# A change to a kernel

A Trainium2 kernel in raw Bass. Each change is traced through the code before it is run; then its result is given, and at the end why.

## The inputs

From the reference program:

~~~python
D_MODEL = 2048
BATCH = 1
SEQ = 256
DEPTH = 1
HEAD_DIM = 128
A_Q_HEADS = 8
A_KV_HEADS = 2
A_WINDOW = 128
A_BLOCK = 128
B_HEADS = 8
GRID_W = 64
B_WIN_R = 8
B_WIN_C = 16
B_QBLK_R = 8
B_QBLK_C = 16
D_FF = 5632
MACARON_W = 0.5
RMS_EPS = 1e-6
NEG_INF = -1e30
A_Q_W = A_Q_HEADS * HEAD_DIM
A_KV_W = A_KV_HEADS * HEAD_DIM
B_W = B_HEADS * HEAD_DIM
IN_PROJ_W = A_Q_W + 2 * A_KV_W + 3 * B_W + 2 * D_MODEL
kernel_name = "hybrid_window_gqa_natten2d_macaron"
_drawn_inputs = setup_inputs
def setup_inputs(seed: int = 0) -> dict:
    key = jax.random.key(seed)
    ks = jax.random.split(key, 20)
    f32 = jnp.float32
    def w(k, shape, fan_in):
        return jax.random.normal(k, shape, f32) * (fan_in ** -0.5)
    def gain(k):
        return 1.0 + 0.05 * jax.random.normal(k, (DEPTH, D_MODEL), f32)
    return {
        "x": jax.random.normal(ks[0], (BATCH, SEQ, D_MODEL), f32),
        "ffn1_pre_g": gain(ks[1]),
        "ffn1_w_in": w(ks[2], (DEPTH, D_MODEL, 2 * D_FF), D_MODEL),
        "ffn1_w_out": w(ks[3], (DEPTH, D_FF, D_MODEL), D_FF),
        "ffn1_post_g": gain(ks[4]),
        "mix_pre_g": gain(ks[5]),
        "w_in": w(ks[6], (DEPTH, D_MODEL, IN_PROJ_W), D_MODEL),
        "b_gate": 0.01 * jax.random.normal(ks[7], (DEPTH, 2 * D_MODEL), f32),
        "sink_a": jax.random.normal(ks[8], (DEPTH, A_Q_HEADS), f32),
        "rpb_b": 0.02 * jax.random.normal(ks[9], (DEPTH, B_HEADS, 2 * B_WIN_R - 1, 2 * B_WIN_C - 1), f32),
        "w_up_a": w(ks[10], (DEPTH, A_Q_W, D_MODEL), A_Q_W),
        "w_up_b": w(ks[11], (DEPTH, B_W, D_MODEL), B_W),
        "w_out": w(ks[12], (DEPTH, D_MODEL, D_MODEL), D_MODEL),
        "mix_post_g": gain(ks[13]),
        "ffn2_pre_g": gain(ks[14]),
        "ffn2_w_in": w(ks[15], (DEPTH, D_MODEL, 2 * D_FF), D_MODEL),
        "ffn2_w_out": w(ks[16], (DEPTH, D_FF, D_MODEL), D_FF),
        "ffn2_post_g": gain(ks[17]),
    }
def setup_inputs(seed=0):
    import zlib
    import numpy as np
    out = dict(_drawn_inputs(seed))
    spreads = {}
    factors = {'b_gate': 8.0, 'rpb_b': 6.602, 'ffn2_post_g': 3.582}
    for name, (base, spread) in spreads.items():
        noise = np.random.default_rng([zlib.crc32(name.encode()), seed]).standard_normal(out[name].shape)
        drawn = base * np.exp(spread * noise) if base else spread * noise
        out[name] = __import__('jax').numpy.asarray(drawn.astype(out[name].dtype))
    for name, factor in factors.items():
        out[name] = (out[name] * factor).astype(out[name].dtype)
    return out
~~~

## The kernel

This version passes the check below. Parts that the changes do not touch are left out, as marked.

~~~python
import concourse.bass as bass
from concourse import mybir
import numpy as np
F32 = mybir.dt.float32
F32R = mybir.dt.float32r
ALU = mybir.AluOpType
ACT = mybir.ActivationFunctionType
AX = mybir.AxisListType
P = 128
SEQ = 256
TT = SEQ // P
D = 2048
DC = D // P
DFF = 5632
FC = DFF // P
NB = 512
QK_BLOCKS = 9
# ... lines 18 to 35 left out
OUT_S = 4
S_OPS = 8
def out_order(pair):
    a, b = [[(side, k) for k in range(2 * OUT_S, FC, 2)] for side in range(2)]
# ... lines 40 to 43 left out
def placed(order):
    places, op, piece = [], 0, 0
    for side, k in order:
        places.append((side, k, op, piece))
        op, piece = (op + S_OPS, piece + 2) if side == 2 else (op + 2, piece + 1)
    return places
OUT_PLACES = [placed(out_order(pair)) for pair in range(2)]
PAIR_OPS = 2 * FC + 4 * OUT_S
PAIR_PIECES = FC
SUMS_DONE = [max(o + S_OPS for side, k, o, p in places if side == 2) for places in OUT_PLACES]
A_DONE = [max(o + (S_OPS if side == 2 else 2) for side, k, o, p in places if side != 1) for places in OUT_PLACES]
OUT_DONE = [A_DONE[0], PAIR_OPS, PAIR_OPS + A_DONE[1], 2 * PAIR_OPS]
FOLD_AT = [SUMS_DONE[pair] + 8 for pair in range(2)]
EVAC_AT = [FOLD_AT[0] + 4, A_DONE[1] + 8]
FFN_IN_BLOCKS = 2 * DFF // NB
# ... lines 59 to 65 stand in the diff
GATE_OPS = 12
MIXED_OPS = 28
LOOP_OPS = GATE_OPS + MIXED_OPS
LOOP_PIECES = 12
# ... lines 70 to 91 stand in the diff
C_GATE = C_QKV + QK_BLOCKS * DC
C_UP = C_GATE + GATE_BLOCKS * DC
C_WOUT = C_UP + OUT_BLOCKS * 2 * A_Q
C_F2IN = C_WOUT + OUT_BLOCKS * DC
C_F2OUT = C_F2IN + IN_OPS
C_END = C_F2OUT + 2 * PAIR_OPS
B_F1IN = 0
# ... lines 99 to 121 left out
def chunks_through(b):
    if b == B_QKV:
        return C_QKV + DC + SKEW
    if b in (B_WOUT, B_WOUT + 1):
        return C_WOUT + len(CROSSED) - 4 * (B_WOUT + 1 - b)
    for first_b, c, ends in ((B_F2OUT, C_F2OUT, OUT_DONE), (B_F1OUT, C_F1OUT, OUT_DONE), (B_F2IN, C_F2IN, IN_DONE),
                             (B_F1IN, C_F1IN, IN_DONE)):
        if first_b <= b < first_b + len(ends):
            return c + ends[b - first_b]
    for first_b, first_c, chunks in ((B_WOUT, C_WOUT, DC), (B_UP, C_UP, 8), (B_QKV, C_QKV, DC)):
        if b >= first_b:
            return first_c + (b - first_b + 1) * chunks
P_F1OUT = IN_PIECES
P_QKV = P_F1OUT + 2 * PAIR_PIECES
# ... lines 136 to 143 stand in the diff
    for c, first in ((C_F2OUT, P_F2OUT), (C_F1OUT, P_F1OUT)):
        if first <= piece < first + 2 * PAIR_PIECES:
            pair, p = divmod(piece - first, PAIR_PIECES)
            side, k, o, at = [x for x in OUT_PLACES[pair] if x[3] <= p][-1]
            return c + pair * PAIR_OPS + o + (4 if side == 2 else 2)
    for c, first in ((C_F2IN, P_F2IN), (C_F1IN, 0)):
        if first <= piece < first + IN_PIECES:
            return c + IN_ENDS[piece - first]
    return C_QKV + 2 * (piece - P_QKV) + 2
def supers_through(piece):
    count = 0
    for first in (P_F1OUT, P_F2OUT):
        for pair in range(2):
            count += sum(side == 2 and first + pair * PAIR_PIECES + p <= piece for side, k, o, p in OUT_PLACES[pair])
# ... lines 158 to 160 left out
def in_second_ring(c):
    return any(n - WS <= c < n or n + WS <= c < n + 2 * WS for n in (C_QKV, C_F2IN))
def slots_of(c):
    return 2 * WS if any(n - WS <= c < n + 2 * WS for n in (C_QKV, C_F2IN)) else WS
def roots_through(norm, t=0):
# ... lines 166 to 170 left out
def layer_kernel(nc, x, ffn1_pre_g, ffn1_w_in, ffn1_w_out, ffn1_post_g, mix_pre_g, w_in, b_gate,
# ... lines 172 to 175 left out
    with ctx:
# ... lines 177 to 185 left out
        XH, o_xh = place("XH", [P, DC, SEQ], F32R)
        XL, o_xl = place("XL", [P, DC, SEQ], F32R)
        MH, o_m = place("MH", [P, FC, SEQ], F32R)
        ML, _ = place("ML", [P, FC, SEQ], F32R)
        raw, _ = place("raw", [P, RAW, 2, NB], F32)
        WH, _ = place("WH", [P, WS, NB], F32R)
        WL, _ = place("WL", [P, WS, NB], F32R)
# ... lines 193 to 209 left out
        QT, _ = place("QT", [P, 26, SEQ], F32, o); o += 26 * SEQ * 4
        V, _ = place("V", [P, TT, 10 * HD], F32, o); o += TT * 10 * HD * 4
# ... lines 212 to 214 left out
        YH, _ = place("YH", [P, 8, 2, SEQ], F32R, o); o += 8 * 2 * SEQ * 4
# ... lines 216 to 220 left out
        EH, _ = place("EH", [P, WS, NB], F32R, o_m)
        EL, _ = place("EL", [P, WS, NB], F32R, o_m + FC * SEQ * 4)
# ... lines 223 to 230 left out
        Z, _ = place("Z", [P, TT, NB], F32, o_yl)
        Y, _ = place("Y", [P, TT, NB], F32, o_yl + 4096)
# ... lines 233 to 237 left out
        SL, _ = place("SL", [P, 4, NB], F32, o_left)
        SR, _ = place("SR", [P, 4, NB], F32, o_left + FC * SEQ * 4)
        TX, _ = place("TX", [P, 4, NB], F32, o_yl + 8192)
# ... lines 241 to 288 left out
        hi_ready, lo_ready, chunk_done = sem("hi_ready"), sem("lo_ready"), sem("chunk_done")
# ... lines 290 to 297 left out
        m_ready, mt_hi, mt_lo = map(sem, ["m_ready", "mt_hi", "mt_lo"])
# ... lines 299 to 313 left out
        def _(sp):
# ... lines 315 to 335 left out
            def load(chunk, weights, first, chunks, block, more=0, units=None, di=0, at=0, z=Z, y=Y, gap=4):
                for k in range(0, chunks, 2):
                    if units is not None and k == at:
                        store_blocks(z, units, di)
                    if units is not None and k == at + gap:
                        fetch_blocks(y, units, di)
                    piece = piece_of(chunk + k)
                    if piece >= RAW:
                        sp.wait_ge(lo_ready, ops_through(piece - RAW) + more)
                    src = weights[bass.ds(block, 1), first + k:first + k + 2, :, :].rearrange("b c p n -> p (b c) n")
                    sp.dma_start(raw[:, piece % RAW, :, :], src).then_inc(raw_landed[piece % RAW], 16)
# ... lines 347 to 354 left out
            def load_piece(piece, weights, block, k):
                sp.wait_ge(lo_ready, ops_through(piece - RAW))
# ... lines 357 to 360 left out
            def load_out(c_out, weights, units):
                for pair in range(2):
                    first = piece_of(c_out) + pair * PAIR_PIECES
                    for side, k, o, p in OUT_PLACES[pair]:
                        if pair == 0 and p == 8:
                            store_blocks(Z, units, 0)
                        if pair == 0 and p == 10:
                            fetch_blocks(Y, units, 0)
                        if side == 2:
                            load_piece(first + p, weights, 2 * pair, k)
                            load_piece(first + p + 1, weights, 2 * pair + 1, k)
                        else:
                            load_piece(first + p, weights, 2 * pair + side, k)
            def enter(n, c0, weights, other, units):
                load(c0, weights, 0, SKEW, 0)
                load(c0 + SKEW, weights, 0, SKEW, other)
                load(c0 + DC, weights, SKEW, 2, 0)
                store_blocks(Z, units, 0)
                load(c0 + DC + 2, weights, SKEW + 2, 2, 0)
                store_second(n)
                fetch_blocks(Y, units, 0)
                fetch_second(n)
                load(c0 + DC + 4, weights, SKEW + 4, 4, 0)
                load(c0 + DC + SKEW, weights, SKEW, SKEW, other)
            def load_part(piece, weights, block, k, di=0):
                sp.wait_ge(lo_ready, ops_through(piece - RAW) + LOOP_OPS * di)
                src = weights[bass.ds(block, 1), k:k + 2, :, :].rearrange("b c p n -> p (b c) n")
                sp.dma_start(raw[:, piece % RAW, :, :], src).then_inc(raw_landed[piece % RAW], 16)
            def load_sums(c, weights, block, part, di=0):
                sp.wait_ge(lo_ready, c - 4 + LOOP_OPS * di)
                half = part % 2 * 2
                src = weights[bass.ds(block + part // 2 * PAIRS, 1), half:half + 2, :, :].rearrange("b c p n -> p (b c) n")
                sp.dma_start((SL, SR)[part // 2][:, half:half + 2, :], src).then_inc(sums_landed, 16)
            def load_mixed(piece, weights, block, units, di=0):
                for j in range(6):
                    if j == 1:
                        store_blocks(Z, units, di)
                    if j == 3:
                        fetch_blocks(Y, units, di)
                    load_part(piece + j, weights, block, 4 + 2 * j, di)
            def ffn(c_in, c_out, wi, wo, z0, begun=0):
                if begun:
                    load(c_in + begun, wi, begun - DC, 2 * DC - begun, PAIRS)
                else:
                    enter(2, c_in, wi, PAIRS, z0)
                piece = piece_of(c_in)
                for j in range(8):
                    load_part(piece + O_GATE1 // 2 + j, wi, 1, 2 * j)
                    if 2 <= j < 6:
                        load_sums(c_in + O_GATE1, wi, 2, j - 2)
                for j in range(2):
                    load_part(piece + P_LOOP - 8 + j, wi, 1 + PAIRS, 2 * j)
                load_mixed(piece + P_LOOP - 6, wi, 1 + PAIRS, z0 + 1)
                with sp.Fori(0, LOOPS) as i:
                    for j in range(6):
                        load_part(piece + P_LOOP + j, wi, i + 2, 4 + 2 * j, i)
                        if j >= 2:
# ... lines 418 to 427 stand in the diff
                sp.dma_start(xT[:, c:c + k, :], x_turned[c // 2, :, 0:k, :]).then_inc(xT_landed[i], 16)
            def load_chunk(c):
                done = raw_landed[c // 2] if c % 2 else even_landed[c // 2]
                sp.dma_start(raw[:, c // 2, c % 2, :], W1I[0, c, :, :]).then_inc(done, 16)
            load_xT(0)
            load_chunk(0)
            load_chunk(1)
# ... lines 435 to 437 left out
            for c in range(4, 8, 2):
                load_xT(c // 2 + 1)
                load(C_F1IN + c, W1I, c, 2, 0)
            for c in range(8, 12, 2):
                load_xT(c // 2 + 1)
            load(C_F1IN + 8, W1I, 8, 4, 0)
            for c in range(12, DC, 2):
                load_xT(c // 2 + 1)
            for j in range(2):
                sp.dma_start(h[:, :, j * NB:(j + 1) * NB], x_tiles[:, :, j * NB:(j + 1) * NB]).then_inc(x_landed[j], 16)
                load(C_F1IN + 12 + 2 * j, W1I, 12 + 2 * j, 2, 0)
            for j in range(2, 4):
                sp.dma_start(h[:, :, j * NB:(j + 1) * NB], x_tiles[:, :, j * NB:(j + 1) * NB]).then_inc(x_landed[j], 16)
                load(C_F1IN + DC + 2 * j - 4, W1I, 2 * j - 4, 2, DFF // NB)
            ffn(C_F1IN, C_F1OUT, W1I, W1O, Z_F1, DC + 4)
            enter(1, C_QKV, WIN, 1, Z_N1 + 1)
            for b in range(2, QK_BLOCKS + 1):
                if b == 2:
                    load(C_QKV + b * DC, WIN, 0, DC, b, 0, Z_QK + b - 1, 0, 4, gap=2)
                elif 2 <= b < 2 + len(QK_HEADS):
                    load(C_QKV + b * DC, WIN, 0, DC, b, 0, Z_QK + b - 1)
                else:
                    load(C_QKV + b * DC, WIN, 0, DC, b)
            for g in range(1, GATE_BLOCKS):
                chunk, block_in = C_GATE + g * DC, QK_BLOCKS + g
                load(chunk, WIN, 0, 6, block_in)
                store_probs(g - 1)
                load(chunk + 6, WIN, 6, 4, block_in)
                fetch_probs(g - 1)
                load(chunk + 10, WIN, 10, 6, block_in)
            load(C_UP, UPA, 0, 6, 0)
            store_probs(GATE_BLOCKS - 1)
            load(C_UP + 6, UPA, 6, 2, 0)
            load(C_UP + 8, UPB, 0, 2, 0)
            fetch_probs(GATE_BLOCKS - 1)
            load(C_UP + 10, UPB, 2, 6, 0)
            for u in range(1, OUT_BLOCKS):
                if u < 2:
                    load(C_UP + u * 16, UPA, 0, 8, u)
                else:
                    load(C_UP + u * 16, UPA, 0, 8, u, 0, Z_MIX + u - 1, 0, 0, Zmix, Ymix)
                load(C_UP + u * 16 + 8, UPB, 0, 8, u)
            load(C_WOUT, WOUT, 0, 12, 0, 0, Z_N2 - 1, 0, 0, Zmix, Ymix)
            load(C_WOUT + 12, WOUT, 0, 12, 1, 0, Z_N2, 0, 4, Zmix, Ymix, 0)
            load(C_WOUT + 24, WOUT, 12, 4, 0)
            load(C_WOUT + 28, WOUT, 12, 4, 1)
            for b in range(2, OUT_BLOCKS):
                load(C_WOUT + b * DC, WOUT, 0, DC, b)
# ... lines 486 to 492 left out
        def _(pool):
# ... lines 494 to 519 left out
            pool.wait_ge(chunk_done, C_F1OUT)
# ... lines 521 to 523 left out
            pool.wait_ge(chunk_done, C_QKV)
# ... lines 525 to 527 left out
            for hd in range(B_H):
                for r in range(ROWS):
                    pool.wait_ge(chunk_done, C_QKV + hd * DC + 12 + 4 * r)
# ... lines 531 to 547 left out
            pool.wait_ge(chunk_done, C_F2OUT)
# ... lines 549 to 552 left out
        def _(act):
            def split_hi(c, more=0):
                if c in (0, 2):
                    act.wait_ge(even_landed[c // 2], 16)
                elif c % 2 == 0 or c in (1, 3):
                    act.wait_ge(raw_landed[piece_of(c) % RAW], 16 * (piece_of(c) // RAW + 1) + more * (16 // (2 * RAW)))
                if c >= WS:
                    act.wait_ge(chunk_done, c - slots_of(c) + 1 + more)
                act.activation(weight_hi(c), raw[:, piece_of(c) % RAW, c % 2, :], ACT.Copy).then_inc(hi_ready, 1)
            def piece_hi(op, piece, di=0):
                act.wait_ge(raw_landed[piece % RAW], 16 * (piece // RAW + 1) + 16 * (LOOP_PIECES // RAW) * di)
                for i in range(2):
                    act.wait_ge(chunk_done, op + i - slots_of(op + i) + 1 + LOOP_OPS * di)
                    act.activation(weight_hi(op + i), raw[:, piece % RAW, i, :], ACT.Copy).then_inc(hi_ready, 1)
            def super_hi(op, pa, s):
                pb = pa + 1
                piece_hi(op, pa)
# ... lines 570 to 576 left out
            def copy_bank(done_at, out, bank, di):
                act.wait_ge(chunk_done, done_at + LOOP_OPS * di)
                act.activation(out, tp[:, bank, :], ACT.Copy).then_inc(copied, 1)
            def mixed_hi(c, piece, d, b, norm, units, first, di=0):
                left = 2 * (b % 2)
                for kind, j, o in MIXED:
                    if o == 6:
                        silu_gate(b, norm, units, di)
# ... lines 585 to 596 left out
                    if kind == "r":
                        piece_hi(c + o, piece + j, di)
                    else:
                        if j == B11:
                            act.wait_ge(sums_landed, 64 * (d + 1) + 64 * di)
                        if j in (T1, T2, T3, T4):
                            act.wait_ge(x_ready, 4 * d + j_step(j) + 4 * di)
# ... lines 604 to 610 stand in the diff
                act.activation(out, S32[:, :, :, :].rearrange("p k s t -> p (k s t)"),
                               ACT.Copy).then_inc(sums_hi, 1)
            def copy_first(c, n, pair):
                act.wait_ge(chunk_done, c + SUMS_DONE[pair])
                act.activation(fold[:, 2, :], tp[:, 0, :], ACT.Copy).then_inc(first_copied, 1)
            def folded_squares(b, norm, j, count):
                act.wait_ge(folded, count)
                out_squares(b, norm, j)
            def out_pair(c, b, norm, n, pair, z0):
                first = piece_of(c - pair * PAIR_OPS) + pair * PAIR_PIECES
                for side, k, o, p in OUT_PLACES[pair]:
                    if side == 2:
                        super_hi(c + o, first + p, 2 * OUT_S * n + OUT_S * pair + k // 2)
                    else:
                        piece_hi(c + o, first + p)
                    if pair == 0 and o == 10:
                        round_sums(3 * n + 1, XH[:, 0:4, :])
                    if pair == 0 and o == 26:
                        round_sums(3 * n + 2, XH[:, 4:8, :])
                    if pair == 0 and o == 28:
                        fetched_hi(Y, z0 + DFF // NB - 1, MH, FC - 4)
# ... lines 632 to 637 left out
            def first_hi(c):
# ... lines 639 to 641 left out
                act.activation(XH[:, c, :], xT[:, c, :], ACT.Copy, scale=gainT[:, c:c + 1]).then_inc(xt_hi, 1)
            def normed_hi(n, u):
                c = unit_tile(u)[0]
                act.wait_ge(xt_turned, (UNITS - LATE) * (n - 1) + u + 1)
                act.activation(unit_of(XH, u), turned(u), ACT.Copy,
                               scale=gainT[:, n * DC + c:n * DC + c + 1]).then_inc(xt_hi, 1)
            def late_hi(n, a):
# ... lines 649 to 653 left out
                act.activation(by_tile(XH[:, c, :]), late_turned(a), ACT.Copy,
# ... lines 655 to 667 left out
            def silu_gate(b, norm, z_before=None, di=0, more=0):
                act.wait_ge(chunk_done, chunks_through(b) + LOOP_OPS * di + more)
                act.wait_ge(rstd_ready, roots_through(norm))
                if z_before is not None:
                    act.wait_ge(blocks_turned, TT * z_before + TT * di)
                for t in range(TT):
                    act.activation(tmp[:, t, :], acc[:, 2 * (b % 2) + t, :], ACT.Silu,
                                   scale=rstd[:, norm, t:t + 1]).then_inc(acc_freed[b % 2], 1)
            def fetched_hi(y, z, dst, first, di=0):
                act.wait_ge(blocks_landed, 64 * (z + 1) + 64 * di)
                for t in range(TT):
                    act.activation(dst[:, bass.ds(first, 4), t * P:(t + 1) * P].rearrange("p a (i s) -> p a i s", i=4),
                                   y[:, t, :].rearrange("p (i a s) -> p a i s", i=4, a=4), ACT.Copy).then_inc(mt_hi, 1)
# ... lines 681 to 694 left out
            def enter(n, chunk, b_last):
                for c in range(WS):
                    split_hi(chunk + c)
                half_squares(b_last, 2 * n - 1, 0)
                for c in range(8, 11):
                    split_hi(chunk + c)
# ... lines 701 to 705 left out
                split_hi(chunk + 11)
                for u in range(8, 12):
                    normed_hi(n, u)
                split_hi(chunk + 12)
                for u in range(12, 16):
                    normed_hi(n, u)
                for c in range(13, DC):
                    split_hi(chunk + c)
# ... lines 714 to 716 left out
                for c in range(DC):
                    split_hi(chunk + DC + c)
# ... lines 719 to 724 left out
            def ffn(c_in, c_out, b_in, b_out, z0, norm, n):
                if n == 0:
                    for c in range(DC):
                        first_hi(c)
                        split_hi(c_in + c)
                        if c >= 14:
                            h_square(0, 0, c - 14)
                    for c in range(DC):
                        split_hi(c_in + DC + c)
                        if c < 6:
                            h_square(0, c // TT + 1, c % TT)
                        if c == 14:
                            silu_gate(b_in, norm)
                else:
                    silu_gate(b_in, norm, more=SKEW)
                last, piece, first = PAIRS - 1, piece_of(c_in), (LOOPS + 1) * (n // 2)
                for j in range(8):
                    piece_hi(c_in + O_GATE1 + 2 * j, piece + O_GATE1 // 2 + j)
                    if j == 4:
                        round_sums(3 * (n // 2), MH[:, FC - 4:FC, :])
                for j in range(2):
                    piece_hi(c_in + O_MIXED1 - 4 + 2 * j, piece + P_LOOP - 8 + j)
                mixed_hi(c_in + O_MIXED1, piece + P_LOOP - 6, first, b_in + 2, norm, z0 + 1, 0)
                with act.Fori(0, LOOPS) as i:
                    for j in range(6):
# ... lines 750 to 768 stand in the diff
                act.wait_ge(blocks_landed, 64 * (Z_QK + q + 1))
                act.activation(QT[:, first:first + k, 0:P].rearrange("p a (i s) -> p a i s", i=4),
                               Y[:, 0, :].rearrange("p (i a s) -> p a i s", i=4, a=4)[:, 0:k, :, :], ACT.Copy).then_inc(qt_act, 1)
            def exps(n, hd, a_head):
                act.wait_ge(nmax_ready, n + 1)
                if a_head:
# ... lines 775 to 781 left out
            def sigmoids(u):
                for side in range(2):
                    b = B_GATE + side * OUT_BLOCKS + u
                    act.wait_ge(acc_freed[b % 2], freed_before(b) + TT)
                    for t in range(TT):
                        g = gates[:, t, side * D + u * NB:side * D + (u + 1) * NB]
# ... lines 788 to 793 left out
            ffn(C_F1IN, C_F1OUT, B_F1IN, B_F1OUT, Z_F1, 0, 0)
            enter(1, C_QKV, B_QKV - 1)
            for b in range(2, QK_BLOCKS):
                for c in range(DC):
                    split_hi(C_QKV + b * DC + c)
# ... lines 799 to 801 left out
            for g in range(GATE_BLOCKS):
                for c in range(DC):
                    split_hi(C_GATE + g * DC + c)
# ... lines 805 to 811 left out
            for u in range(OUT_BLOCKS):
                for c in range(16):
                    split_hi(C_UP + u * 16 + c)
# ... lines 815 to 819 left out
                    if u >= 2 and c == 5:
                        fetched_hi(Ymix, Z_MIX + u - 2, XH, 4 * (u - 2))
            for k in range(len(CROSSED)):
                split_hi(C_WOUT + k)
                if k == 5:
                    fetched_hi(Ymix, Z_N2 - 2, XH, 8)
                if k == 18:
                    fetched_hi(Ymix, Z_N2 - 1, XH, 12)
            for b in range(2, OUT_BLOCKS):
                for c in range(DC):
                    split_hi(C_WOUT + b * DC + c)
# ... lines 831 to 834 left out
            enter(2, C_F2IN, B_F2IN - 1)
            ffn(C_F2IN, C_F2OUT, B_F2IN, B_F2OUT, Z_F2, 4, 2)
# ... lines 837 to 839 left out
        def _(dve):
# ... lines 841 to 845 left out
            def split_lo(c, more=0):
                dve.wait_ge(hi_ready, c + 1 + more)
                dve.tensor_tensor(weight_lo(c), raw[:, piece_of(c) % RAW, c % 2, :],
                                  weight_hi(c).bitcast(F32), ALU.subtract).then_inc(lo_ready, 1)
            def piece_lo(op, piece, di=0):
                for i in range(2):
                    dve.wait_ge(hi_ready, op + i + 1 + LOOP_OPS * di)
                    dve.tensor_tensor(weight_lo(op + i), raw[:, piece % RAW, i, :],
                                      weight_hi(op + i).bitcast(F32), ALU.subtract).then_inc(lo_ready, 1)
            def two_lo(op, two, di=0, count=2):
                at = op % WS
                dve.wait_ge(hi_ready, op + count + LOOP_OPS * di)
                dve.tensor_tensor(WL[:, at:at + 2, :], two, WH[:, at:at + 2, :].bitcast(F32), ALU.subtract).then_inc(lo_ready, count)
# ... lines 859 to 868 left out
            def seed_right(c, b, d, di=0):
                dve.wait_ge(chunk_done, c + LOOP_OPS * di)
                dve.wait_ge(copied, 5 * (d + 1) + 5 * di)
                dve.tensor_tensor(acc[:, 2 * (b % 2):2 * (b % 2) + 2, :], tp[:, 1:3, :],
                                  TX[:, 0, :].unsqueeze(1).broadcast_to([P, 2, NB]), ALU.add).then_inc(seeded, 1)
            def mixed_lo(c, piece, d, z, first, di=0):
                for kind, j, o in MIXED:
                    if kind == "r":
                        piece_lo(c + o, piece + j, di)
                    else:
                        two_lo(c + o, operand(j), di, 4 if j == T4 else 2)
                    if (kind, j) == ("s", B11):
# ... lines 881 to 887 stand in the diff
                left = raw[:, min(a, b):max(a, b) + 1:abs(b - a), 0, :][:, ::1 if a < b else -1, :]
                for p in (pa, pa + 1):
                    dve.wait_ge(raw_landed[p % RAW], 16 * (p // RAW + 1))
                dve.tensor_tensor(T32[:, 0:2, :], raw[:, b, :, :], left, ALU.subtract).then_inc(t_ready, 1)
                two_lo(op, raw[:, a, :, :])
                dve.wait_ge(t_ready, 3 * s + 1)
                dve.tensor_tensor(T32[:, 3, :], raw[:, b, 1, :], T32[:, 0, :], ALU.subtract).then_inc(t_ready, 1)
                dve.wait_ge(hi_ready, op + 4)
                dve.tensor_tensor(weight_lo(op + 2), raw[:, b, 1, :], weight_hi(op + 2).bitcast(F32),
                                  ALU.subtract).then_inc(lo_ready, 2)
# ... lines 898 to 901 left out
            def form_sums(batch, hi, lo):
                if batch:
                    dve.wait_ge(sums_lo, batch)
                dve.tensor_tensor(X32[:, :, :, :].rearrange("p k c s -> p (k c) s"), hi.bitcast(F32), lo.bitcast(F32),
                                  ALU.add).then_inc(sums_step, 1)
                (a11, a21), (a12, a22) = [[X32[:, :, c, t * P:(t + 1) * P] for t in range(TT)] for c in range(2)]
                s1, s2, s3, s4 = [S32[:, :, s, :] for s in range(4)]
                for i, (o, x, y, op) in enumerate(((s1, a21, a22, ALU.add), (s2, s1, a11, ALU.subtract),
                                                   (s3, a11, a21, ALU.subtract), (s4, a12, s2, ALU.subtract))):
                    dve.wait_ge(sums_step, 5 * batch + i + 1)
                    dve.tensor_tensor(o, x, y, op).then_inc(sums_step, 1)
# ... lines 913 to 932 left out
            def out_pair(c, b, n, pair, m0, norm):
                first = piece_of(c - pair * PAIR_OPS) + pair * PAIR_PIECES
                for side, k, o, p in OUT_PLACES[pair]:
                    if side == 2:
                        super_lo(c + o, first + p, 2 * OUT_S * (n // 2) + OUT_S * pair + k // 2)
                    else:
                        piece_lo(c + o, first + p)
                    if pair == 0 and o == 8:
                        gate_times_up(b - 1, norm)
                    if pair == 0 and o == 10:
                        split_sums(3 * (n // 2) + 1, XH[:, 0:4, :], XL[:, 8:12, :])
                    if pair == 0 and o == 12:
                        dve.wait_ge(mt_lo, TT * (m0 + 2))
# ... lines 946 to 962 left out
            def first_lo(c):
                dve.wait_ge(xt_hi, c + 1)
                dve.scalar_tensor_tensor(out=XL[:, c, :], in0=xT[:, c, :], scalar=gainT[:, c:c + 1],
                                         in1=XH[:, c, :].bitcast(F32), op0=ALU.mult, op1=ALU.subtract).then_inc(xt_lo, 1)
# ... lines 967 to 989 left out
            def gate_times_up(b, norm, di=0):
                dve.wait_ge(chunk_done, chunks_through(b) + LOOP_OPS * di)
                dve.wait_ge(acc_freed[(b - 1) % 2], freed_before(b - 1) + TT + 2 * di)
                dve.wait_ge(rstd_ready, roots_through(norm))
                for t in range(TT):
                    dve.scalar_tensor_tensor(out=tmp[:, t, :], in0=acc[:, 2 * (b % 2) + t, :],
                                             scalar=rstd[:, norm, t:t + 1], in1=tmp[:, t, :],
                                             op0=ALU.mult, op1=ALU.mult).then_inc(acc_freed[b % 2], 1)
                dve.wait_ge(acc_freed[b % 2], freed_before(b) + TT + 2 * di)
                turn_blocks(Z)
# ... lines 1000 to 1003 left out
            def fetched_lo(y, j, hi, lo, first, di=0):
                for t in range(TT):
                    dve.wait_ge(mt_hi, TT * j + t + 1 + TT * di)
                    dve.tensor_tensor(lo[:, bass.ds(first, 4), t * P:(t + 1) * P].rearrange("p a (i s) -> p a i s", i=4),
                                      y[:, t, :].rearrange("p (i a s) -> p a i s", i=4, a=4),
                                      hi[:, bass.ds(first, 4), t * P:(t + 1) * P].bitcast(F32).rearrange("p a (i s) -> p a i s", i=4),
                                      ALU.subtract).then_inc(mt_lo, 1)
# ... lines 1011 to 1035 left out
            def enter(n, chunk, b_last, gp, weight):
# ... lines 1037 to 1059 left out
                split_lo(chunk + 10)
# ... lines 1061 to 1064 left out
                split_lo(chunk + 11)
                for t in range(TT):
                    turn_late(n, t, Z2, D - NB, second_turned)
                for c in range(12, DC):
                    split_lo(chunk + c)
                for c in range(DC):
                    split_lo(chunk + DC + c)
# ... lines 1072 to 1080 left out
            def ffn(c_in, c_out, b_in, b_out, m0, norm, n):
                if n == 0:
                    for c in range(DC):
                        first_lo(c)
                        split_lo(c_in + c)
                    for c in range(DC):
                        split_lo(c_in + DC + c)
# ... lines 1088 to 1090 left out
                last, piece, first = PAIRS - 1, piece_of(c_in), (LOOPS + 1) * (n // 2)
                for j in range(8):
                    piece_lo(c_in + O_GATE1 + 2 * j, piece + O_GATE1 // 2 + j)
                    if j == 1:
                        dve.wait_ge(xt_lo, DC + UNITS * n)
                        form_sums(3 * (n // 2), XH[:, 0:4, :], XL[:, 0:4, :])
                    if j == 4:
                        gate_times_up(b_in + 1, norm)
                    if j == 5:
                        split_sums(3 * (n // 2), MH[:, FC - 4:FC, :], ML[:, FC - 4:FC, :])
# ... lines 1101 to 1104 left out
                for j in range(2):
                    piece_lo(c_in + O_MIXED1 - 4 + 2 * j, piece + P_LOOP - 8 + j)
                mixed_lo(c_in + O_MIXED1, piece + P_LOOP - 6, first, m0, 0)
                with dve.Fori(0, LOOPS) as i:
                    for j in range(6):
                        piece_lo(c_in + O_LOOP + 2 * j, piece + P_LOOP + j, i)
                        if j == 3:
                            gate_times_up(b_in + 3, norm, i)
                            seed_right(c_in + O_LOOP, b_in + 5, first, i)
                        if j == 4:
                            form_t(T1, first + 1, i)
                        if j == 5:
# ... lines 1117 to 1138 stand in the diff
                b = B_QKV + q
                dve.wait_ge(chunk_done, chunks_through(b))
                if q == 0:
                    dve.wait_ge(rstd_ready, roots_through(2))
                for t in range(TT):
                    a, r = acc[:, 2 * (b % 2) + t, :], rstd[:, 2, t:t + 1]
                    if q in (0, 1, 3, 4):
# ... lines 1146 to 1162 left out
            def copy_qt(q, first, k):
                dve.wait_ge(blocks_landed, 64 * (Z_QK + q + 1))
                dve.tensor_copy(QT[:, first:first + k, P:2 * P].rearrange("p a (i s) -> p a i s", i=4),
                                Y[:, 1, :].rearrange("p (i a s) -> p a i s", i=4, a=4)[:, 0:k, :, :]).then_inc(qt_dve, 1)
# ... lines 1167 to 1305 left out
        def _(pe):
# ... lines 1307 to 1311 left out
            def chunk(c, b, hi, lo, first, last, more=0, again=False):
                pe.wait_ge(lo_ready, c + 1 + more)
                for t in range(TT):
                    mm = half(c, b, t, hi, lo, first, last, again)
                mm.then_inc(chunk_done, 1)
# ... lines 1317 to 1321 left out
            def skewed_end(c0, b, chunks, hi, lo, n, again=False):
                for c in range(chunks - SKEW, chunks):
                    pe.wait_ge(lo_ready, c0 + c + 1)
# ... lines 1325 to 1331 left out
            def product(out, op, hi, lo, first, last, di=0, again=False):
                pe.wait_ge(lo_ready, op + 1 + LOOP_OPS * di)
# ... lines 1334 to 1336 left out
            def products(op, group, d, b, di):
# ... lines 1338 to 1345 left out
                for q in range(IN_S):
# ... lines 1347 to 1353 left out
                    last = q == IN_S - 1
                    product(out, op + q, hi, lo, fresh and q == 0, last, di, not fresh).then_inc(
                        chunk_done, 3 if group == T4 and last else 1)
            def piece(c, b, k, first, last, di=0, again=False):
                for i in range(2):
                    chunk(c + i, b, XH[:, k + i, :], XL[:, k + i, :], first and i == 0, last and i == 1, LOOP_OPS * di, again)
# ... lines 1360 to 1367 left out
            def superblock(op, b, q, hi, lo, ends):
                left, right = 2 * (b % 2), 2 * ((b + 1) % 2)
                k, first, last = 2 * q, q == 0, q == OUT_S - 1
# ... lines 1371 to 1373 left out
                product(tp[:, 0, :], op, h11, l11, first, last).then_inc(chunk_done, 1)
                product(acc[:, left, :], op + 1, h12, l12, False, ends[0]).then_inc(chunk_done, 1)
                product(acc[:, right, :], op + 2, sh[:, 3, :], sl[:, 3, :], first, ends[2]).then_inc(chunk_done, 2)
                product(tp[:, 3, :], op + 4, sh[:, 0, :], sl[:, 0, :], first, last).then_inc(chunk_done, 1)
                product(tp[:, 2, :], op + 5, sh[:, 2, :], sl[:, 2, :], first, last).then_inc(chunk_done, 1)
                product(acc[:, left + 1, :], op + 6, h22, l22, False, ends[1]).then_inc(chunk_done, 1)
                product(tp[:, 1, :], op + 7, sh[:, 1, :], sl[:, 1, :], first, last).then_inc(chunk_done, 1)
            def out_pair(c, b, n, pair, m0):
# ... lines 1382 to 1388 left out
                for side, k, o, p in OUT_PLACES[pair]:
                    if pair == 0 and o == 0:
                        pe.wait_ge(mt_lo, TT * (m0 + last_block))
                    if pair == 0 and side == 0 and k == 4 * last_block:
                        pe.wait_ge(mt_lo, TT * (m0 + last_block + 1))
# ... lines 1394 to 1406 left out
                    for i in range(2):
                        hi, lo = MH[:, k + i, :], ML[:, k + i, :]
                        pe.wait_ge(lo_ready, c + o + i + 1)
# ... lines 1410 to 1416 left out
            def acc_free(b, di=0):
                if freed_before(b):
                    pe.wait_ge(acc_freed[b % 2], freed_before(b) + 2 * di)
# ... lines 1420 to 1427 left out
            def first_block(c0, b):
# ... lines 1429 to 1431 left out
                for t in range(TT):
                    pe.matmul(acc[:, t, :], XH[:, 0, t * P:(t + 1) * P], weight_hi(c0), start=True, stop=False)
                pe.wait_ge(xt_lo, 1)
                for t in range(TT):
                    pe.matmul(acc[:, t, :], XL[:, 0, t * P:(t + 1) * P], weight_hi(c0), start=False, stop=False)
                pe.wait_ge(lo_ready, 1)
                for t in range(TT):
                    mm = pe.matmul(acc[:, t, :], XH[:, 0, t * P:(t + 1) * P], weight_lo(c0), start=False, stop=False)
                mm.then_inc(chunk_done, 1)
                for c in range(1, DC):
                    pe.wait_ge(xt_lo, c + 1)
                    chunk(c0 + c, b, XH[:, c, :], XL[:, c, :], c == 0, c == DC - 1)
            def enter(n, c0, b):
                units = DC + UNITS * (n - 1)
                acc_free(b)
                for c in range(SKEW):
                    pe.wait_ge(xt_lo, units + c + 1)
                    pe.wait_ge(lo_ready, c0 + c + 1)
                    half(c0 + c, b, 0, XH[:, c, :], XL[:, c, :], c == 0, False)
# ... lines 1451 to 1453 left out
                for c in range(SKEW):
                    pe.wait_ge(xt_lo, units + SKEW + c + 1)
                    half(c0 + c, b, 1, XH[:, c, :], XL[:, c, :], c == 0, False).then_inc(chunk_done, 1)
# ... lines 1457 to 1459 left out
                acc_free(b + 1)
                for c in range(SKEW):
                    chunk(c0 + SKEW + c, b + 1, XH[:, c, :], XL[:, c, :], c == 0, False)
                for c in range(SKEW, DC):
                    pe.wait_ge(xt_lo, units + SKEW + c + 1)
                    chunk(c0 + SKEW + c, b, XH[:, c, :], XL[:, c, :], False, c == DC - 1)
                for c in range(SKEW, DC):
                    chunk(c0 + DC + c, b + 1, XH[:, c, :], XL[:, c, :], False, c == DC - 1)
            def ffn(c_in, c_out, b_in, b_out, m0, n):
                first = 0 if n else LOOPS + 1
                if n:
                    acc_free(b_in + 1)
                    for c in range(DC):
                        chunk(c_in + DC + c, b_in + 1, XH[:, c, :], XL[:, c, :], c == 0, c == DC - 1)
                acc_free(b_in + 2)
                for j in range(8):
                    piece(c_in + O_GATE1 + 2 * j, b_in + 2, 2 * j, j == 0, j == 7)
                acc_free(b_in + 3)
                pe.wait_ge(lo_ready, c_in + O_MIXED1 - 3)
                for bank in range(1, 3):
                    pe.matmul(tp[:, bank, :], XH[:, 0, 0:P], weight_hi(c_in + O_MIXED1 - 4), start=True, stop=True)
                for j in range(2):
                    piece(c_in + O_MIXED1 - 4 + 2 * j, b_in + 3, 2 * j, j == 0, False)
                pe.wait_ge(sums_lo, 1 if n else 4)
                mixed(c_in + O_MIXED1, b_in + 3, first, False)
                with pe.Fori(0, LOOPS) as i:
                    for j in range(6):
                        piece(c_in + O_LOOP + 2 * j, b_in + 4, 4 + 2 * j, False, j == 5, i, True)
                    mixed(c_in + O_LOOP + GATE_OPS, b_in + 5, first + 1, True, i)
# ... lines 1489 to 1499 stand in the diff
                if n == 0:
                    pe.wait_ge(qt_act, len(QK_HEADS))
                    pe.wait_ge(qt_dve, len(QK_HEADS))
                if n >= 2:
                    pe.wait_ge(logits_ready, n - 1)
                for t in range(TT):
                    mm = pe.matmul(tp[:, bank, t * SEQ:(t + 1) * SEQ], QT[:, qi, t * P:(t + 1) * P], QT[:, ki, :],
# ... lines 1507 to 1524 left out
            first_block(C_F1IN, B_F1IN)
            ffn(C_F1IN, C_F1OUT, B_F1IN, B_F1OUT, M_F1, 1)
            enter(1, C_QKV, B_QKV)
            for j in range(2, QK_BLOCKS):
                acc_free(B_QKV + j)
                for c in range(DC):
                    chunk(C_QKV + j * DC + c, B_QKV + j, XH[:, c, :], XL[:, c, :], c == 0, c == DC - 1)
            for g in range(GATE_BLOCKS):
                acc_free(B_GATE + g)
                for c in range(DC):
# ... lines 1535 to 1539 left out
                    chunk(C_GATE + g * DC + c, B_GATE + g, XH[:, c, :], XL[:, c, :], c == 0, c == DC - 1)
            for u in range(OUT_BLOCKS):
                for side in range(2):
                    b = B_UP + 2 * u + side
                    acc_free(b)
                    for c in range(8):
                        if u == 0 and side == 0 and c == 0:
                            pe.wait_ge(y_lo, 14)
                        if u == 0 and side == 0 and c == 3:
                            both_values(GATE_BLOCKS - 1)
                        if u == 0 and side == 0 and c == 7:
                            pe.wait_ge(y_lo, 16)
                        chunk(C_UP + u * 16 + side * 8 + c, b, YH[:, c, side, :], YL[:, c, side, :], c == 0, c == 7)
# ... lines 1553 to 1598 left out
~~~

## The check

Each version is built for the chip and then run in the instruction-level simulator with its race detector on. The run must end, and the outputs must be finite and agree with the reference within bounds. A version can fail by a data race, a semaphore race, a deadlock, NaN or inf, wrong values, a read of memory that it has not written, or a refusal by the build. The simulator fills memory that was never written with NaN and refuses most reads of bytes that still belong to an earlier tile.

## Change 1, to the kernel above

~~~diff
--- before.py
+++ after.py
@@ -59,7 +59,7 @@
 OUT_BLOCKS = D // NB
 PAIRS = DFF // NB
 IN_S = 2
-LOOPS = PAIRS - 4
+LOOPS = PAIRS - 3
 B11, T2, B21, T3, B22, T1, T4 = range(7)
 MIXED = (("r", 0, 0), ("s", B11, 2), ("r", 1, 4), ("s", T2, 6), ("s", B21, 8), ("r", 2, 10), ("s", T3, 12), ("s", B22, 14),
          ("r", 3, 16), ("s", T1, 18), ("s", T4, 20), ("r", 4, 24), ("r", 5, 26))
@@ -70,22 +70,22 @@
 O_GATE1 = 2 * DC
 O_MIXED1 = O_GATE1 + DC + 4
 O_LOOP = O_MIXED1 + MIXED_OPS
-O_PAIR9 = O_LOOP + LOOPS * LOOP_OPS
-O_PAIR10 = O_PAIR9 + 2 * GATE_OPS
-IN_OPS = O_PAIR10 + 2 * DC
+O_LAST = O_LOOP + LOOPS * LOOP_OPS
+O_END = O_LAST + 2 * GATE_OPS
+IN_OPS = O_END
 P_LOOP = O_MIXED1 // 2 + 6
-P_PAIR9 = P_LOOP + LOOPS * LOOP_PIECES
-IN_PIECES = P_PAIR9 + LOOP_PIECES + DC
+P_LAST = P_LOOP + LOOPS * LOOP_PIECES
+IN_PIECES = P_LAST + LOOP_PIECES
 def mixed_ends(o):
     return [o + at + 2 for kind, j, at in MIXED if kind == "r"]
 IN_ENDS = [2 * p + 2 for p in range(O_MIXED1 // 2)] + mixed_ends(O_MIXED1)
 for i in range(LOOPS):
     IN_ENDS += [O_LOOP + i * LOOP_OPS + 2 * j + 2 for j in range(6)] + mixed_ends(O_LOOP + i * LOOP_OPS + GATE_OPS)
-IN_ENDS += [O_PAIR9 + 2 * j + 2 for j in range(LOOP_PIECES + DC)]
+IN_ENDS += [O_LAST + 2 * j + 2 for j in range(LOOP_PIECES)]
 IN_DONE = [DC, 2 * DC, 3 * DC, O_LOOP]
 for i in range(LOOPS):
     IN_DONE += [O_LOOP + i * LOOP_OPS + GATE_OPS, O_LOOP + (i + 1) * LOOP_OPS]
-IN_DONE += [O_PAIR9 + GATE_OPS, O_PAIR9 + 2 * GATE_OPS, O_PAIR10 + DC, O_PAIR10 + 2 * DC]
+IN_DONE += [O_LAST + GATE_OPS, O_LAST + 2 * GATE_OPS]
 C_F1IN = 0
 C_F1OUT = C_F1IN + IN_OPS
 C_QKV = C_F1OUT + 2 * PAIR_OPS
@@ -136,8 +136,8 @@
 P_F2IN = P_QKV + (C_F2IN - C_QKV) // 2
 P_F2OUT = P_F2IN + IN_PIECES
 def piece_of(c):
-    for first_c, first in ((C_F2OUT, P_F2OUT), (C_F2IN + O_PAIR9, P_F2IN + P_PAIR9), (C_QKV, P_QKV), (C_F1OUT, P_F1OUT),
-                           (C_F1IN + O_PAIR9, P_PAIR9), (C_F1IN, 0)):
+    for first_c, first in ((C_F2OUT, P_F2OUT), (C_F2IN + O_LAST, P_F2IN + P_LAST), (C_QKV, P_QKV), (C_F1OUT, P_F1OUT),
+                           (C_F1IN + O_LAST, P_LAST), (C_F1IN, 0)):
         if c >= first_c:
             return first + (c - first_c) // 2
 def ops_through(piece):
@@ -418,10 +418,8 @@
                             load_sums(c_in + O_LOOP, wi, i + 3, j - 2, i)
                     load_mixed(piece + P_LOOP + 6, wi, i + 2 + PAIRS, z0 + 2, i)
                 for j in range(6):
-                    load_part(piece + P_PAIR9 + j, wi, PAIRS - 2, 4 + 2 * j)
-                load_mixed(piece + P_PAIR9 + 6, wi, 2 * PAIRS - 2, z0 + PAIRS - 2)
-                load(c_in + O_PAIR10, wi, 0, DC, PAIRS - 1)
-                load(c_out - DC, wi, 0, DC, 2 * PAIRS - 1, 0, z0 + PAIRS - 1)
+                    load_part(piece + P_LAST + j, wi, PAIRS - 1, 4 + 2 * j)
+                load_mixed(piece + P_LAST + 6, wi, 2 * PAIRS - 1, z0 + PAIRS - 1)
                 load_out(c_out, wo, z0 + PAIRS)
             def load_xT(i):
                 c, k = XT_PIECES[i]
@@ -604,7 +602,7 @@
                         act.wait_ge(chunk_done, c + o + 2 - WS + LOOP_OPS * di)
                         at = (c + o) % WS
                         act.activation(WH[:, at:at + 2, :], operand(j), ACT.Copy).then_inc(hi_ready, 4 if j == T4 else 2)
-                    if j == 3 and kind == "r":
+                    if j == 5 and kind == "r":
                         fetched_hi(Y, units - 1, MH, first + 4 * di, di)
             def round_sums(batch, out):
                 act.wait_ge(sums_step, 5 * (batch + 1))
@@ -750,19 +748,11 @@
                         piece_hi(c_in + O_LOOP + 2 * j, piece + P_LOOP + j, i)
                     mixed_hi(c_in + O_LOOP + GATE_OPS, piece + P_LOOP + 6, first + 1, b_in + 4, norm, z0 + 2, 4, i)
                 for j in range(12):
-                    piece_hi(c_in + O_PAIR9 + 2 * j, piece + P_PAIR9 + j)
+                    piece_hi(c_in + O_LAST + 2 * j, piece + P_LAST + j)
                     if j == 8:
-                        silu_gate(b_in + 2 * (PAIRS - 2), norm, z0 + PAIRS - 2)
+                        silu_gate(b_out - 2, norm, z0 + last)
                     if j == 10:
-                        fetched_hi(Y, z0 + PAIRS - 3, MH, 4 * (PAIRS - 3))
-                for c in range(DC):
-                    split_hi(c_in + O_PAIR10 + c)
-                for c in range(DC):
-                    split_hi(c_out - DC + c)
-                    if c == 5:
                         fetched_hi(Y, z0 + last - 1, MH, 4 * last - 4)
-                    if c == 8:
-                        silu_gate(b_out - 2, norm, z0 + last)
                 for pair in range(2):
                     out_pair(c_out + pair * PAIR_OPS, b_out + 2 * pair, norm, n // 2, pair, z0)
             def copy_qt(q, first, k):
@@ -881,7 +871,7 @@
                         form_t(T3, d, di)
                     if (kind, j) == ("s", B21):
                         form_t(T4, d, di)
-                    if (kind, j) == ("r", 3):
+                    if (kind, j) == ("r", 5):
                         fetched_lo(Y, z, MH, ML, first + 4 * di, di)
             def super_lo(op, pa, s):
                 a, b = pa % RAW, (pa + 1) % RAW
@@ -1117,22 +1107,14 @@
                             form_t(T2, first + 1, i)
                     mixed_lo(c_in + O_LOOP + GATE_OPS, piece + P_LOOP + 6, first + 1, m0 + 1, 4, i)
                 for j in range(12):
-                    piece_lo(c_in + O_PAIR9 + 2 * j, piece + P_PAIR9 + j)
+                    piece_lo(c_in + O_LAST + 2 * j, piece + P_LAST + j)
                     if j == 3:
-                        gate_times_up(b_in + 2 * (PAIRS - 2) - 1, norm)
-                        seed_right(c_in + O_PAIR9, b_in + 2 * (PAIRS - 2) + 1, first + LOOPS)
+                        gate_times_up(b_out - 3, norm)
+                        seed_right(c_in + O_LAST, b_out - 1, first + LOOPS)
+                    if j == 8:
+                        form_sums(3 * (n // 2) + 1, MH[:, 0:4, :], ML[:, 0:4, :])
                     if j == 10:
-                        fetched_lo(Y, m0 + PAIRS - 3, MH, ML, 4 * (PAIRS - 3))
-                for c in range(DC):
-                    split_lo(c_in + O_PAIR10 + c)
-                    if c == 8:
-                        gate_times_up(b_out - 3, norm)
-                for c in range(DC):
-                    split_lo(c_out - DC + c)
-                    if c == 5:
                         fetched_lo(Y, m0 + last - 1, MH, ML, 4 * last - 4)
-                    if c == 12:
-                        form_sums(3 * (n // 2) + 1, MH[:, 0:4, :], ML[:, 0:4, :])
                 for pair in range(2):
                     out_pair(c_out + pair * PAIR_OPS, b_out + 2 * pair, n, pair, m0, norm)
             def read_qkv(q):
@@ -1489,11 +1471,7 @@
                 for j in range(12):
                     if j == 6:
                         pe.wait_ge(seeded, first + LOOPS + 1)
-                    piece(c_in + O_PAIR9 + 2 * j, b_in + j // 6, 4 + 2 * (j % 6), False, j % 6 == 5, 0, True)
-                for side in range(2):
-                    acc_free(b_out - 2 + side)
-                    for c in range(DC):
-                        chunk(c_in + O_PAIR10 + side * DC + c, b_out - 2 + side, XH[:, c, :], XL[:, c, :], c == 0, c == DC - 1)
+                    piece(c_in + O_LAST + 2 * j, b_in + j // 6, 4 + 2 * (j % 6), False, j % 6 == 5, 0, True)
                 for pair in range(2):
                     out_pair(c_out + pair * PAIR_OPS, b_out + 2 * pair, 0 if n else 1, pair, m0)
             def scores(n, qi, ki, bank):
~~~

### Trace

1. Hunks in order.
 - Constants: `LOOPS` 7→8; `O_PAIR9/O_PAIR10` become `O_LAST`, `O_END`; `IN_PIECES`, `IN_ENDS`, `IN_DONE` and `piece_of` follow, moving every later op and piece number.
 - sp: the last pair loads through `load_part`/`load_mixed` (blocks `PAIRS - 1` and `2 * PAIRS - 1`); two full `load` calls go.
 - act: in `mixed_hi`, `fetched_hi` moves from `j == 3` to `j == 5` (MH, Y, `mt_hi`). The tail drops 32 `split_hi` and shifts `silu_gate` and `fetched_hi` by one pair.
 - dve: the same move for `fetched_lo` (ML, `mt_lo`); the tail shifts `gate_times_up`, `seed_right` and `fetched_lo`, and `form_sums` moves to `j == 8`.
 - pe: the tail uses `O_LAST`; the dense pair with its `acc_free` goes.

2. Op and piece counts. PAIRS = 5632/512 = 11. O_GATE1 = 32, O_MIXED1 = 52, O_LOOP = 80, O_LAST = 80 + 8·40 = 400, IN_OPS = 424 (was 416). P_LOOP = 32, P_LAST = 32 + 96 = 128, IN_PIECES = 140 (was 144). `IN_ENDS` has 26 + 6 + 8·12 + 12 = 140 entries, one per piece. `IN_DONE` has 4 + 16 + 2 = 22 entries, matching `FFN_IN_BLOCKS` = 22; entries 20 and 21 are 412 and 424. The tables agree.

3. Do the rings stay aligned? `enter` fills `range(WS)` and then goes on at 8, which fixes WS = 8. 400, 424, C_QKV = 424 + 208 = 632 and C_F2IN = 632 + 400 = 1032 are all multiples of 8, so pair writes at `op % WS` never straddle the end. `in_second_ring` is relative to C_QKV and C_F2IN, both still multiples of 8. RAW's definition is left out, but raw slots and landing counts derive from `piece % RAW` and `piece // RAW`, and pieces stay consecutive (P_F1OUT = 140, P_QKV = 228, P_F2IN = 428). `LOOP_PIECES // RAW` concerns the unchanged 12. This closes.

4. Is every weight block covered once? Pair 1's mixed part uses sums of pair 2: `load_sums(c_in + O_GATE1, wi, 2, ...)`. Trip i loads sums of pair i+3: trip 0 pair 3, trip 4 pair 7, trip 7 pair 10. The gate pieces of trip i take block i+2, so trip 7 handles pair 9. The tail takes block 10 and block 21 from chunk 4 on, chunks 0..3 having come from trip 7's superblock. Covered.

5. Counts tied to `LOOPS`. There are nine mixed parts per FFN, and `first = (LOOPS + 1) * (n // 2)` is 0 then 9; pe has `0 if n else LOOPS + 1` with n = 1 then 0, the same. The tail's `seed_right` has d = first + 8 and waits `copied` 5·9 = 45 in the first FFN, nine parts at five copies. pe waits `seeded` ≥ 9; eight seeds in the loop and one in the tail give nine. `sums_landed` 64·(d+1) at trip 7, d = 8, is 576: pair 1's load and eight in the loop, 64 each. Met exactly.

6. Block shifts in the tail. b_out = b_in + 22, so `gate_times_up(b_out - 3)` is pair 9's up block and waits for `chunk_done` entry 19 = 400. `silu_gate(b_out - 2)` is pair 10's gate and waits for 412. `seed_right(..., b_out - 1)` has the parity of pair 10's up. pe's `b_in + j // 6` has the same parities since 22 is even. The dropped `acc_free` belonged to the dense pair; pair 10's gate and up are now opened by trip 7's `mixed` and by the seed, as in other trips. `products`' own waits are in unprinted lines.

7. Could the tail deadlock? sp loads piece 134, then stores, waiting for pair 9's turn. dve gives it at its `j == 3`, piece 131, already loaded. dve there needs `chunk_done` 400, which depends only on trip 7. pe's ops 412 and up wait for `seeded`, from the same `j == 3`. act at `j == 8` waits for 412; the ops before that need hi and lo parts already issued. The fetch precedes piece 137, and act and dve take it at piece 138. Then `mt_lo` = TT·(m0 + 10) before the output pair. No cycle.

8. Block destinations. Pair 1's mixed part puts unit z0 into MH 0..3; trip i puts pair i+1 into tiles 4+4i..7+4i, so trip 7 writes 32..35. The tail writes 36..39, and `out_pair` writes 40..43 over the rounded sums of batch 0. All 44 are filled once.

9. Does trip 7's write to MH 32..35 hit live data? SL sits at `o_left` and SR at `o_left + FC * SEQ * 4`, the offset from MH to ML, so they appear to lie over MH and ML; `o_left` is unprinted. The passing kernel wrote MH 28..31 in its last trip with SL live and keeps sums in 40..43, which leaves tiles 32..39, 8 KiB, SL's size exactly. Then SL[:, 0:2] lies over MH 32..35 and SR[:, 0:2] over ML 32..35. The new trip does reach staged weights.

10. Are their reads finished? The fetch now follows `("r", 5, 26)`. `piece_hi` at c+27 waits `chunk_done` ≥ c+27-8+1 = c+20, so pe has completed op c+19, and through pe's `lo_ready` waits dve has finished the lo parts of B11, T2, B21, T3, B22 and T1. act has waited `x_ready` for T1..T4 before reading each, so every `form_t` is complete. One remaining candidate is dve's `two_lo` of T4, ops c+20..23, which `chunk_done` ≥ c+20 does not cover.

11. Is T4 in tiles 32..35? `operand` and `form_t` are unprinted. By `load_sums`, the first halves hold block rows 0..1 and the second halves rows 2..3. T3 is formed right after B11 and T4 right after B21, which fits reuse of those spots. T4 would then be in SL[:, 2:4], tiles 36..39, untouched until the tail. On that layout the old values in 32..35 are B11 or T3, whose lo ended by c+14. The printed lines give no conflict.

12. dve's `fetched_lo` over SR[:, 0:2]: dve has waited `hi_ready` for c+28, so act's reads are done. Reloading SL for trip 7 waited for trip 6's lo at its op 24, and no further reload follows in this FFN. The tail's write to 36..39 comes after `chunk_done` ≥ 414, past every T4 read.

13. `form_sums` batch 1 at `j == 8` reads MH/ML 0..3, written in pair 1 and followed by many completed waits on `mt_hi`. It waits `sums_lo` ≥ 1, set in pair 1. Before it dve waited `hi_ready` for 418, act having seen `chunk_done` ≥ 410, so all superblock work is over. Its rounding into XH 0..3 stays in `out_pair` at o = 10, where `chunk_done` ≥ c_out + 4, past the last read of XH.

14. Operands keep legal engines and memories, and nothing new is allocated. Pair 10 now uses the same sum scheme as pairs 2..9, so its rounding matches theirs. The riskiest new access is act's write of MH 32..35 in trip 7 over staged weights, closed by the c+20 wait behind `("r", 5, 26)` and by `x_ready`. A data race there, through the unprinted place of T4, is the only remaining doubt; the forecast is a pass.

Verdict before the run: it passes the check (chance of passing: 83 in 100).

### Result

The version failed with a data race.

~~~text
RaceCondition: Single-core race (core 0)
WRITE(MH_52) without proper synchronization with prior op READ(SL_96) which is DVE instruction #435, but this WRITE is only synchronized with DVE instructions through #434.
Prior Instruction I-5743 : DVE TensorTensor out=[dt.float32r@WL_56_set:[[4096, 128], [1, 1024]]] in=[dt.float32@SL_96_set+512:[[2048, 128], [1024, 2], [1, 512]], dt.float32@WH_55_set:[[4096, 128], [1, 1024]]] op=AluOpType.subtract  update:S[lo_ready]+=4
Current Instruction I-2391 : ACT Activation out=[dt.float32r@MH_52_set:R[Activation_tmp_2389][[11264, 128], [256, 4], [1, 128]]] in=[dt.float32@Y_91_set:[[1024, 128], [32, 4], [128, 4], [1, 32]], 0, 1, 0] func=ActivationFunctionType.Copy  update:S[mt_hi]++1
~~~

## Trying a fix

Step 10 names the uncovered read: DVE #435 is T4's `two_lo` (`lo_ready` += 4). Its SL_96+512, stride 1024, means SL rows 1 and 3, so step 11's placement fails. ACT's MH_52 `fetched_hi`, moved by the change, needs `chunk_done` c + 21; dve's fetch inherits it through `mt_hi`.

~~~diff
--- before.py
+++ after.py
@@ -604,4 +604,5 @@
                         act.activation(WH[:, at:at + 2, :], operand(j), ACT.Copy).then_inc(hi_ready, 4 if j == T4 else 2)
                     if j == 5 and kind == "r":
+                        act.wait_ge(chunk_done, c + 21 + LOOP_OPS * di)
                         fetched_hi(Y, units - 1, MH, first + 4 * di, di)
             def round_sums(batch, out):
~~~

The first T4 product waits `lo_ready` c + 21, reached only by T4's `two_lo`, so its `chunk_done` increment orders that read before the MH write. The hi parts it needs are already issued, and the next `piece_hi` op, c + 28, waits for the same count, so a deadlock is unlikely. The main remaining risk is a second overlap in unprinted placements, such as the buffers of the earlier `form_sums`. Chance of passing: 85 in 100.

The patched version passed the check.

The pass bears out the reported pair: with the added wait, act's MH write follows T4's low part. It is a cure, not tried on a chip. Waiting through pe's first T4 product asks slightly more than dve's read needs, and in trips whose tiles do not overlap `SL` too; the next `piece_hi` waits for the same count anyway. The change is kept whole, and no printed place shows the same slip.

## Why change 1 failed

The rule is the check's: a write over bytes that another engine reads must be ordered after that read. The Trainium skill (the architecture page) says that engines run independently unless a semaphore joins them.

On a chip nothing orders the two either; T4's low part could be formed from overwritten weights. Before the change the loop stopped at tiles 28..31, and the tail wrote 32..35 at `j == 10`, past T4.

The trace in hindsight. Step 11 went wrong. Step 10 had isolated the gap correctly: "`two_lo` of T4, ops c+20..23, which `chunk_done` ≥ c+20 does not cover". Step 11 then set it aside with "T4 would then be in SL[:, 2:4], tiles 36..39", which was assumed from the halves in which `load_sums` loads.

Those halves are load units, not the operand split. The message shows T4 in rows 1 and 3 of `SL`; with `SL` over MH 32..39, as step 9 infers, row 1 lies in tiles 34..35, which trip 7 writes. `operand` is unprinted, so before the run the place of T4 was open, and the gap of step 10 with it. Step 12 covers DVE's write over SR and the reloads, but not act's loop write against T4's read, and step 14's "closed by the c+20 wait" does not hold for T4.

To carry over. When more loop trips push a write into memory that another view still uses, compare the writer's last wait with the last read of every operand staged there. A gap found in the counts stays open unless the printed code, not an assumed layout, closes it.
